# A change to a kernel

A Trainium2 kernel in raw Bass. Each change is traced through the code before it is run; then its result is given, and at the end why.

## The inputs

From the reference program:

~~~python
D_MODEL = 1024
BATCH = 1
SEQ = 512
DEPTH = 2
HEAD_DIM = 64
D_MIX = D_MODEL
DN_HEADS = 6
DN_WIDTH = DN_HEADS * HEAD_DIM
FX_HEADS = 6
FX_WIDTH = FX_HEADS * HEAD_DIM
POOL_GROUPS = 4
POOL_WIDTH = D_MIX - DN_WIDTH - FX_WIDTH
POOL_GROUP_DIM = POOL_WIDTH // POOL_GROUPS
POOL_WINDOWS = (2, 4, 8, 16)
CONV_WIDTH = 4
DN_CHUNK = 64
FX_BLOCK = 128
D_FF = 2816
N_EXPERTS = 8
TOP_K = 2
D_FF_EXPERT = 1536
N_DENSE = (DEPTH + 1) // 2
N_MOE = DEPTH // 2
EPS = 1e-6
N_IN = 4 * DN_WIDTH + 2 * DN_HEADS + 3 * FX_WIDTH + FX_HEADS + POOL_WIDTH
F32 = jnp.float32
DEPTH_2 = 1
CHUNK = 64
N_MEM = 256
A_HEADS = 8
A_HEAD_DIM = 64
A_WIDTH = A_HEADS * A_HEAD_DIM
DECAY_LORA = 64
AAA_LORA = 64
GATE_LORA = 128
LNX_EPS = 64e-5
B_BLOCKS = 8
B_WIDTH = 512
B_BLOCK_DIM = B_WIDTH // B_BLOCKS
B_CONV = 4
LRU_C = 8.0
X_HEADS = 4
X_HEAD_DIM = D_MODEL // X_HEADS
FFN_CONV = 3
NORM_EPS = 1e-6
RWKV_COLS = 3 * A_WIDTH + DECAY_LORA + AAA_LORA + GATE_LORA
_drawn_inputs = setup_inputs
def setup_inputs(seed=0):
    out = dict(first_inputs(seed))
    for name, value in second_inputs(seed + 1).items():
        if name != "x":
            out[name + "_2"] = value
    return out
def setup_inputs(seed=0):
    import zlib
    import numpy as np
    out = dict(_drawn_inputs(seed))
    spreads = {}
    factors = {'fx_qnorm': 3.849,
     'fx_knorm': 3.444,
     'b_in_2': 2.725,
     'k_k_2': 8.0,
     'k_a_2': 3.254,
     'lnx_g_2': 4.09,
     'lnx_b_2': 8.0,
     'conv_b_b_2': 3.892,
     'b_rg_a_2': 8.0,
     'b_rg_x_2': 8.0,
     'norm_x_g_2': 8.0,
     'norm_mem_g_2': 7.849,
     'ffn_conv_b_2': 33.618,
     'norm_ffn_g_2': 8.0}
    for name, (base, spread) in spreads.items():
        noise = np.random.default_rng([zlib.crc32(name.encode()), seed]).standard_normal(out[name].shape)
        drawn = base * np.exp(spread * noise) if base else spread * noise
        out[name] = __import__('jax').numpy.asarray(drawn.astype(out[name].dtype))
    for name, factor in factors.items():
        out[name] = (out[name] * factor).astype(out[name].dtype)
    return out
~~~

## The kernel

This version passes the check below. Parts that the changes do not touch are left out, as marked.

~~~python
import math
from contextlib import ExitStack
import concourse.bass as bass
from concourse import mybir
F32 = mybir.dt.float32
F32R = mybir.dt.float32r
ALU = mybir.AluOpType
ACT = mybir.ActivationFunctionType
AX = mybir.AxisListType
P = 128
T = 512
D = 1024
# ... lines 13 to 18 left out
BANK = 512
# ... lines 20 to 33 left out
class Phase(ExitStack):
# ... lines 35 to 37 left out
    def sb(self, name, shape, dt=F32):
        self.tensors += 1
        return self.enter_context(self.nc.sbuf_tensor(f"{self.what}_{self.tensors}_{name}", shape, dt))
    def banks(self, n=8):
        return self.enter_context(self.nc.psum_tensor(f"{self.what}_psum", [P, n, BANK], F32))
# ... lines 43 to 89 left out
def setup_phase(m, persist):
    nc = m.nc
    rows = row_params(m)
    total = sum(len(names) * n for names, _, n, _, _ in rows)
    stages = -(-total // P)
    m.early = Early(m, EARLY_AT)
    m.ident = persist.sb("ident", [P, P])
    m.ones = persist.sb("ones", [P, P])
    m.pair_ones = persist.sb("pair_ones", [P, P])
    m.params = persist.sb("params", [P, stages * P])
    m.xT = persist.sb("xT", [P, DT, T])
    m.eps = persist.sb("eps", [P, 1])
    m.eye = persist.sb("eye", [P, CH])
    m.hi_at = -(-nc.sbuf_base // 32) * 32
    m.act_hi = persist.sb("act_hi", [P, DT, T], F32R)
    m.lo_at = -(-nc.sbuf_base // 32) * 32
    m.act_lo = persist.sb("act_lo", [P, DT, T], F32R)
    mask_buffers(m, persist)
    with Phase(m, "setup") as ph:
        stage = ph.sb("stage", [P, stages, P])
        xs = ph.sb("xs", [P, TT, D])
        ps = ph.banks()
# ... lines 112 to 118 stand in the diff
                m.columns[name] = at + v * n
            done = 0
            while done < len(names) * n:
                k = min(len(names) * n - done, P - at % P)
                for o in (0, HD) if twice else (0,):
                    places.append((at // P, at % P, k, o, width, src[done:done + k, :]))
                at += k
                done += k
        @block.gpsimd
        def _(pool):
            pool.memset(stage[:, :, :], 0.0).then_inc(zeroed, 1)
            pool.memset(m.ident[:, :], 0.0).then_inc(const, 1)
            pool.memset(m.ones[:, :], 1.0).then_inc(const, 1)
            pool.memset(m.eps[:, :], EPS).then_inc(const, 1)
            pool.memset(m.pair_ones[:, :], 0.0).then_inc(const, 1)
            pool.wait_ge(const, 4)
            pool.memset(m.pair_ones[0:HD, 0:HD], 1.0).then_inc(const, 1)
            pool.memset(m.pair_ones[HD:P, HD:P], 1.0).then_inc(const, 1)
            pool.wait_ge(const, 6)
            pool.affine_select(out=m.ident[:, :], in_=m.ident[:, :], compare_op=ALU.not_equal, fill=1.0, base=0,
                               pattern=[[-1, P]], channel_multiplier=1).then_inc(const, 1)
# ... lines 140 to 181 left out
    def __init__(self, m, ph, ps, x, gain, hi, lo, n=T, full=None, rstd=None, keep=None):
# ... lines 183 to 335 left out
        self.after, self.tiles_a_group = after, tiles_a_group
# ... lines 337 to 358 left out
        with eng.Fori(int(peel), pairs) as i:
            for k in range(2):
                body(i, k)
    if groups % 2:
        body(pairs, 0)
def dense_phase(m, make_jobs, what="dense", first=None, then=None, slot_size=SLOT):
    nc = m.nc
    with Phase(m, what) as ph:
        raw = [ph.sb(f"raw{s}", [P, slot_size]) for s in range(2)]
        w_hi = [ph.sb(f"w_hi{s}", [P, slot_size], F32R) for s in range(2)]
        w_lo = [ph.sb(f"w_lo{s}", [P, slot_size], F32R) for s in range(2)]
        ps = ph.banks()
        landed = [[ph.sem(f"landed{s}{q}") for q in range(2)] for s in range(2)]
        first = first and first(ph, ps[:, 7:8])
        rounded, split, full, taken = (ph.sem(s) for s in ("rounded", "split", "full", "taken"))
        if first:
            part_rounded, part_split = ph.sem("part_rounded"), ph.sem("part_split")
        jobs = make_jobs(ph, ps, first)
        jobs, aside = jobs if isinstance(jobs, tuple) else (jobs, None)
        assert all(job.kt * job.nf * P <= slot_size for job in jobs)
# ... lines 379 to 385 stand in the diff
        for job in jobs:
            group0.append(g)
            land0.append([list(x) for x in at])
            for r in range(job.groups):
                for q in range(2):
                    at[(g + r) % 2][q] += 16 * job.loads[q]
            job.taken, job.base = taken, 2 + g
            g += job.groups
        def place(j, i, k):
            job = jobs[j]
            slot = (group0[j] + k) % 2
            return slot, i * 2 + (group0[j] + k), [
                i * (16 * job.loads[q]) + (land0[j][slot][q] + 16 * job.loads[q] * (k // 2 + 1)) for q in range(2)]
        def bank(j, k):
            return 4 * ((group0[j] + k) % 2)
        def is_early(j, i, k):
            return j == 0 and k == 0 and isinstance(i, int) and i == 0
        def raw_view(j, i, k, q):
            if q == 0 and is_early(j, i, k):
                return m.early.view(jobs[0].kt, jobs[0].heads * P)
# ... lines 406 to 697 left out
    m.before = persist.sb("before", [P, CH])
# ... lines 699 to 738 left out
            keep(m.level[half, l, :], 0, [[-2 * b, blocks], [0, 2], [0, b]], 1)
            keep(m.level[half, l, :], b - 1, [[2 * b, blocks], [0, 2], [0, b]], -1)
        step(pool.memset(mask.rearrange("p (j h b) -> p j h b", h=2, b=b)[:, :, 0, :], 0.0))
    step(pool.memset(m.causal[:, :], 0.0))
    keep(m.causal[:, :], 0, [[-1, P]], 1, fill=-1e30)
class Rule:
    pass
def chunk_phase(m, r):
    nc = m.nc
    H, pairs = r.heads, r.heads // 2
    L = 6
    with Phase(m, "chunk") as ph:
        nt, nb, x, xt, p1 = (ph.sb(n, [P, pairs, 2, TT, CH]) for n in ("nt", "nb", "x", "xt", "p1"))
        ak, qk = p1, x
        z = r.b_t.rearrange("p j (k t n) -> p j k t n", k=2, t=TT)
        ps = ph.banks()
        formed, masked = ph.sem("formed"), ph.sem("masked")
        raw_b, raw_k = ph.sem("raw_b"), ph.sem("raw_k")
        swapped, nt_swapped = ph.sem("swapped"), ph.sem("nt_swapped")
        p1_full, p1_kept, x_full, xt_full, x_new, xt_new = (
# ... lines 759 to 765 stand in the diff
        eight = lambda mask: mask.unsqueeze(1).unsqueeze(1).to_broadcast([P, 2, TT, CH])
        def raw(b, w):
            return ps[:, b:b + 2, w * TT * CH:(w + 1) * TT * CH].rearrange("p k (t n) -> p k t n", t=TT)
        def at_two(b, out, bank, t):
            return ps[rows(out), b + bank, t * CH:(t + 1) * CH]
        def one(b):
            return ps[:, b, :].rearrange("p (k t n) -> p k t n", k=2, t=TT)
        def at(b, out, k, t):
            return ps[rows(out), b, (k * TT + t) * CH:(k * TT + t + 1) * CH]
        by_chunk = ([(k, half, t) for t in range(TT) for k, half in ((0, 0), (1, 1))] +
                    [(k, half, t) for t in range(TT) for k, half in ((0, 1), (1, 0))])
        by_head = [(k, half, t) for t in range(TT) for half in range(2) for k in range(2)]
        by_half = [(k, half, t) for t in range(TT) for k in range(2) for half in range(2)]
        n_forms = 4
        def step_of(l, p):
            return l * pairs + p + 1
        def from_1(l, p):
            return (l - 1) * pairs + p + 1
        @block.gpsimd
        def _(pool):
# ... lines 786 to 925 left out
                    first_level(p - 1)
            first_level(pairs - 1)
            for l in range(1, L):
                for p in range(pairs):
                    if l < L - 1:
                        dve.wait_ge(x_full, from_1(l, p))
                        dve.wait_ge(x_new, step_of(l - 1, p))
                        dve.tensor_tensor(x[:, p], x[:, p], one(4 + (from_1(l, p) - 1) % 2), ALU.add).then_inc(x_new, 1)
                    dve.wait_ge(xt_full, from_1(l, p))
                    dve.wait_ge(xt_new, step_of(l - 1, p))
                    dve.tensor_tensor(xt[:, p], xt[:, p], one(6 + (from_1(l, p) - 1) % 2), ALU.add).then_inc(xt_new, 1)
            for p in range(pairs):
                dve.wait_ge(tz_full, p + 1)
                dve.tensor_copy(r.tz_tok[:, :, p * P:(p + 1) * P].rearrange("p t (k d) -> p k t d", k=2),
                                one(4 + p)).then_inc(tz_kept, 1)
def scan_and_read_phase(m, r, then):
    nc = m.nc
    pairs = r.heads // 2
    with Phase(m, "scan") as ph:
        ps = ph.banks()
# ... lines 946 to 952 stand in the diff
            return ps[rows(k), 4 + p, at:at + CH]
        @block.sync
        def _(sp):
            m.early.load(sp, then)
        @block.tensor
        def _(pe):
            def across(c, p, k):
                return pe.matmul(read_place(p, k, c), r.states[rows(k), c, p, :], r.r_t[rows(k), p, c * CH:(c + 1) * CH], start=False,
                          stop=False, skip_group_check=True)
            def within(c, p, k):
                t, o = c // 2, (c % 2) * CH
                return pe.matmul(read_place(p, k, c), r.u_tok[o:o + CH, t, p * P + k * HD:p * P + (k + 1) * HD],
                                 r.qb[o:o + CH, p, k, t, :], start=c == 0, stop=c == NCH - 1, skip_group_check=True)
            for c in range(NCH):
                t, o = c // 2, (c % 2) * CH
                if c:
                    pe.wait_ge(s_new, c + 1)
                    for k in range(2):
                        for p in range(pairs):
                            last = pe.matmul(ps[o:o + CH, k, p * HD:(p + 1) * HD], r.w_t[rows(k), p, c * CH:(c + 1) * CH],
# ... lines 973 to 1025 left out
                dve.wait_ge(full, p + 1)
                y = r.y_t[:, p, :].rearrange("p (t h n) -> p h t n", t=TT, h=2)
                new = ps[:, 4 + p, :].rearrange("p (h t n) -> p h t n", h=2, t=TT)
                dve.tensor_tensor(y, y, new, ALU.add).then_inc(kept, 1)
def turn_part(m, ph, ps, pairs, n=T, banks=8):
    nt = n // P
    tiles = [(src, dst, tile) for src, dst, k in pairs for tile in range(k)]
    turned, kept = ph.sem("turned"), ph.sem("kept")
    def tensor(pe):
        for k, (src, _, tile) in enumerate(tiles):
            if k >= banks:
                pe.wait_ge(kept, k - banks + 1)
            for t in range(nt):
                last = pe.transpose(ps[:, k % banks, t * P:(t + 1) * P], src[:, tile, t * P:(t + 1) * P], m.ident[:, :])
            last.then_inc(turned, 1)
    def vector(dve):
        for k, (_, dst, tile) in enumerate(tiles):
            dve.wait_ge(turned, k + 1)
            dve.tensor_copy(dst[:, :, tile * P:(tile + 1) * P],
                            ps[:, k % banks, 0:n].rearrange("p (t n) -> p t n", t=nt)).then_inc(kept, 1)
    return Part(tensor=tensor, vector=vector)
# ... lines 1047 to 1053 stand in the diff
        @block.vector
        def _(dve):
            turn.vector(dve)
def plain_job(m, w, first, groups, nf, dst, hi=None, lo=None, **more):
    def load(g):
        return two_loads(k_major(w), g * (nf * P) + first, nf)
    def dve(eng, g, b, n):
        size = more.get("n", T)
        view, norm = more["ps"][:, b:b + nf, 0:size], more.get("norm")
        if norm is None:
            return eng.tensor_copy(dst[:, bass.ds(g * nf, nf), :], view)
        return eng.tensor_tensor(dst[:, bass.ds(g * nf, nf), :], view, norm.times(view, nf), ALU.mult)
    return Job(groups, nf, load, hi if hi is not None else m.act_hi, lo if lo is not None else m.act_lo, dve, n=more.get("n", T))
def add_job(m, w, ps, nf=2):
    def load(g):
        return two_loads(k_major(w), g * (nf * P), nf)
    def dve(eng, g, b, n):
        dst = m.xT[:, bass.ds(g * nf, nf), :]
        return eng.tensor_tensor(dst, dst, ps[:, b:b + nf, :], ALU.add)
    return Job(DT // nf, nf, load, m.act_hi, m.act_lo, dve)
class Trio:
    def __init__(self, sources, evict):
        self.sources, self.evict = sources, evict
HALF = DT // 2
COLS = 3 * P
def woven_phase(m, what, make_groups, first, make_aside):
    nc = m.nc
    with Phase(m, what) as ph:
        ph.sb("before_weights", [P, 96])
        raw = [m.early.view(HALF, COLS)] + [ph.sb(f"raw{s}", [P, HALF, COLS]) for s in range(1, 3)]
        w_hi = [ph.sb(f"w_hi{s}", [P, HALF, COLS], F32R) for s in range(2)]
        w_lo = [ph.sb(f"w_lo{s}", [P, HALF, COLS], F32R) for s in range(2)]
        ps = ph.banks()
        landed = [ph.sem(f"landed{s}") for s in range(3)]
        norm = first(ph, ps[:, 7:8])
        norm.weights_before = {1: 0, 4: 1}
        rounded, split, full, taken = (ph.sem(s) for s in ("rounded", "split", "full", "taken"))
        part_rounded, part_split = ph.sem("part_rounded"), ph.sem("part_split")
# ... lines 1092 to 1098 stand in the diff
        early_landed = m.early.sent
        landed_by, total = [], [0, 0, 0]
        for h, (g, _) in enumerate(halves):
            total[h % 3] += 16 * len(groups[g].sources) if h else 0
            landed_by.append(total[h % 3])
        @block.sync
        def _(sp):
            aside.sync(sp)
            for h, (g, k) in enumerate(halves):
                if h == 0:
                    continue
                if h >= 3:
                    sp.wait_ge(split, h - 2)
                at = 0
                for src in groups[g].sources:
                    width = src.shape[2]
                    sp.dma_start(raw[h % 3][:, :, at:at + width], src[:, k * HALF:(k + 1) * HALF, :]).then_inc(landed[h % 3], 16)
                    at += width
                assert at == COLS
        @block.gpsimd
        def _(pool):
# ... lines 1120 to 1227 left out
def dn_aside(m, ph, ps, taken, l, mix, s, r, fx):
# ... lines 1229 to 1242 left out
        ph.sem(n) for n in ("tap", "conv", "silu", "squared", "summed", "logged", "rooted", "normed"))
    (fsquared, fsummed, flogged, frooted, fnormed) = (
        ph.sem(n) for n in ("fsquared", "fsummed", "flogged", "frooted", "fnormed"))
    g_act, g_dve, rows_done, spread, made, turned, kept = (
        ph.sem(n) for n in ("g_act", "g_dve", "rows_done", "spread", "made", "turned", "kept"))
# ... lines 1248 to 1253 left out
    def gpsimd(pool):
# ... lines 1255 to 1264 left out
        pool.memset(r.lhs_rows[0:HD, :], 0.0).then_inc(rows_done, 1)
        pool.wait_ge(consts, CONSTS)
        pool.wait_ge(rows_done, 1)
        pool.memset(r.rhs_rows[:, :], 0.0).then_inc(rows_done, 1)
        pool.wait_ge(rows_done, 2)
        pool.memset(fx.k_even[HD:P, :], 0.0).then_inc(rows_done, 1)
        pool.wait_ge(rows_done, 3)
        pool.memset(r.lhs_rows[R, :], 1.0).then_inc(rows_done, 1)
        pool.memset(r.rhs_rows[32:38, :], 1.0).then_inc(rows_done, 1)
        pool.memset(r.rhs_rows[F, :], 1.0).then_inc(rows_done, 1)
        pool.memset(fx.k_even[96:102, :], 1.0).then_inc(rows_done, 1)
        for o in range(0, P, 32):
            pool.tensor_copy(r.row_of_head[o:o + 32, :], m.ident[o:o + 32, o:o + 6]).then_inc(rows_done, 1)
        if l == 0:
            pool.wait_ge(rows_done, 11)
            make_masks(m, pool, masks_done)
        pool.wait_ge(g_dve, 4)
        pool.tensor_scalar(r.lhs_rows[32:38, :], g[R, :], -1.0, None, ALU.mult).then_inc(rows_done, 1)
        pool.tensor_copy(r.rhs_rows[R, :], g[R, :]).then_inc(rows_done, 1)
        pool.wait_ge(f_dve, 3)
        pool.tensor_scalar(fx.k_even[F, :], kb[F, 2], -1.0, None, ALU.mult).then_inc(rows_done, 1)
        pool.tensor_copy(r.rhs_rows[96:102, :], kb[F, 2]).then_inc(rows_done, 1)
        pool.wait_ge(rows_done, ROWS)
        pool.tensor_scalar(fx.q_even[HD:P, :], r.rhs_rows[HD:P, :], r.row_of_head[HD:P, 0:1], None, ALU.mult).then_inc(rows_done, 1)
    ROWS = 15
    CONSTS = 1 + 8 + sum(win - 1 for _, _, win in groups)
    def taps_of(act, w):
        act.wait_ge(taken, w + 2)
        for t in range(3 * w, 3 * w + 3):
            act.activation(cv[:, t, :], dn[:, t, :], ACT.Identity, scale=col(m, f"dn_conv_{l}_3", t)).then_inc(tap, 1)
    def silu_of(act, w):
        for t in range(3 * w, 3 * w + 3):
            act.wait_ge(conv, 9 * w + 6 + t % 3 + 1)
            act.activation(cv[:, t, :], cv[:, t, :], ACT.Silu).then_inc(silu, 1)
    def squares_of(act, w):
        for t in range(3 * w, 3 * w + 3):
            act.wait_ge(silu, t + 1)
            act.activation((sq_q, sq_k)[w][:, t % 3, :], cv[:, t, :], ACT.Square).then_inc(squared, 1)
    def keep(act, n, dst, p, bank=7):
        act.wait_ge(turned, n)
        act.activation(dst[:, :, p * P:(p + 1) * P], ps[:, bank, :].rearrange("p (t n) -> p t n", t=TT), ACT.Copy).then_inc(kept, 1)
    def head_log(act, w, t):
        act.wait_ge(fsummed, 3 * w + t + 1)
        act.activation((fsq_q, fsq_k)[w][:, t, :], ps[:, 3, :], ACT.Ln, scale=(1.0, 1.0 / HD)[w],
                       bias=(eps_q, m.eps)[w][:, 0:1]).then_inc(flogged, 1)
    def scalar(act, h):
        if h == 1:
            act.wait_ge(taken, 1)
# ... lines 1313 to 1447 left out
    def vector(dve, h):
# ... lines 1449 to 1487 left out
        if h in (10, 11, 12):
            if h == 10:
                dve.wait_ge(g_act, 7)
                dve.wait_ge(rows_done, ROWS)
# ... lines 1492 to 1581 left out
        ph.sem(s) for s in ("v_turned", "v_kept", "even_copied", "even_own", "odd_own", "odd_keys"))
    scored, causal, topped, exped, inverse, normed, turned, kept, out_full, out_kept = (
        ph.sem(s) for s in ("scored", "causal", "topped", "exped", "inverse", "normed", "turned", "kept", "out_full", "out_kept"))
# ... lines 1585 to 1713 left out
    part.exped, part.kept, part.out_kept, part.PIECES, part.PAIRS = exped, kept, out_kept, PIECES, H // 2
    return part
def dn_core_phase(m, layer, r, fx, ready, then):
    nc = m.nc
    pairs, L = 3, 6
    with Phase(m, "core") as ph:
        nt, nb, x, xt, p1 = (ph.sb(n, [P, pairs, 2, TT, CH]) for n in ("nt", "nb", "x", "xt", "p1"))
        held = ph.sb("held", [P, pairs, HD])
        dec = p1
        own = lambda p, k: (x, xt)[k][0:HD, p].rearrange("p k t n -> p (k t n)")
        ps = ph.banks()
        own_0, own_1, own_2, formed, masked = (ph.sem(s) for s in ("own_0", "own_1", "own_2", "formed", "masked"))
        swapped, nt_swapped = ph.sem("swapped"), ph.sem("nt_swapped")
        raw_n, raw_d, raw_q = (ph.sem(s) for s in ("raw_n", "raw_d", "raw_q"))
        low, exped = ph.sem("low"), ph.sem("exped")
        p1_full, p1_kept, x_full, xt_full, x_new, xt_new = (
            ph.sem(s) for s in ("p1_full", "p1_kept", "x_full", "xt_full", "x_new", "xt_new"))
        w_full, w_kept, tz_full, tz_kept = (ph.sem(s) for s in ("w_full", "w_kept", "tz_full", "tz_kept"))
        u_full, u_new, s_full, s_dec, s_new = (ph.sem(s) for s in ("u_full", "u_new", "s_full", "s_dec", "s_new"))
        begun, y_full, y_kept = (ph.sem(s) for s in ("begun", "y_full", "y_kept"))
# ... lines 1734 to 1740 stand in the diff
        eight = lambda mask: mask.unsqueeze(1).unsqueeze(1).to_broadcast([P, 2, TT, CH])
        def one(b):
            return ps[:, b, :].rearrange("p (k t n) -> p k t n", k=2, t=TT)
        def at(b, out, k, t):
            return ps[rows(out), b, (k * TT + t) * CH:(k * TT + t + 1) * CH]
        def two(b):
            return ps[:, b:b + 2, 0:TT * CH].rearrange("p k (t n) -> p k t n", t=TT)
        def at_two(b, out, which, t):
            return ps[rows(out), b + which, t * CH:(t + 1) * CH]
        by_chunk = ([(k, half, t) for t in range(TT) for k, half in ((0, 0), (1, 1))] +
                    [(k, half, t) for t in range(TT) for k, half in ((1, 0), (0, 1))])
        by_head = [(k, half, t) for t in range(TT) for half in range(2) for k in range(2)]
        by_half = [(k, half, t) for t in range(TT) for k in range(2) for half in range(2)]
        order = [(l, p) for l in range(1, L) for p in range(pairs)]
        def step_of(l, p):
            return l * pairs + p + 1
        def from_1(l, p):
            return (l - 1) * pairs + p + 1
        LEVELS = len(order)
        SCAN = LEVELS + pairs
# ... lines 1761 to 2051 left out
def mixer(m, l, then, route=None):
# ... lines 2053 to 2164 left out
def route_phase(m, route, x_tok, x_rows, place, lists, table, slots, spare, piece):
# ... lines 2166 to 2168 left out
    with Phase(m, "route") as ph:
        h, acc = route.h, route.ring[:, 0, :]
        w = m.early.view(DT, E)
        w_landed = m.early.sent
        w_hi, w_lo = ph.sb("w_hi", [P, DT, E], F32R), ph.sb("w_lo", [P, DT, E], F32R)
        root_tok = ph.sb("root_tok", [P, TT])
        by_expert = ph.sb("by_expert", [E, T])
        logits, prob, chosen = (ph.sb(n, [P, TT, E]) for n in ("logits", "prob", "chosen"))
        top = ph.sb("top", [P, TT])
        above, ties, lower = (ph.sb(n, [P, TT, E, E]) for n in ("above", "ties", "lower"))
        ints, more_ints = ph.sb("ints", [P, P], mybir.dt.int32), ph.sb("more_ints", [P, 4, QUAD], mybir.dt.int32)
        rows_i, first_i = ph.sb("rows_i", [P, N], mybir.dt.int32), ph.sb("first_i", [P, 1], mybir.dt.int32)
        own_i = ph.sb("own_i", [P, TT, N], mybir.dt.int32)
        item, expert = ph.sb("item", [P, N]), ph.sb("expert", [P, 1])
        chosen_t, run = ph.sb("chosen_t", [P, T]), ph.sb("run", [P, T])
        tall, wide = ph.sb("tall", [P, T]), ph.sb("wide", [P, 3, N])
        tiles, more, begin, end = (ph.sb(n, [P, 1]) for n in ("tiles", "more", "begin", "end"))
        mine, shift, before = (ph.sb(n, [P, N]) for n in ("mine", "shift", "before"))
        RUN, PROB, NTH, ONE = (slice(32 * q, 32 * q + E) for q in range(4))
        DEEP = 3 * 32 + E
        ps = ph.banks()
        (consts, filled, parts, summed, root, full, by_expert_done, logits_full, centred, exped, turned, kept, stored) = (
            ph.sem(n) for n in ("consts", "filled", "parts", "summed", "root", "full", "by_expert_done", "logits_full", "centred", "exped",
# ... lines 2192 to 2198 stand in the diff
        LIMITS = range(SLOTS, T, SLOTS)
        STEPS, n = {}, 0
        for name, steps in (("prob", 11 + 2 + 2 * TT + 8), ("chosen_t", 1), ("tiles", 2 + 2 * len(LIMITS)), ("wide", 11)):
            n += steps
            STEPS[name] = n
        @block.gpsimd
        def _(pool):
            pool.iota(ints[:, :], [[1, P]], base=1, channel_multiplier=0).then_inc(consts, 1)
            pool.iota(more_ints[:, :, :], [[0, 4], [1, QUAD]], base=P + 1, channel_multiplier=0).then_inc(consts, 1)
            pool.iota(rows_i[:, :], [[1, N]], base=0, channel_multiplier=0).then_inc(consts, 1)
            pool.iota(first_i[:, :], [[0, 1]], base=0, channel_multiplier=1).then_inc(consts, 1)
            pool.iota(own_i[:, :, :], [[P, TT], [0, N]], base=0, channel_multiplier=1).then_inc(consts, 1)
            pool.memset(lower[:, :, :, :], 1.0).then_inc(filled, 1)
            pool.memset(tall[:, :], 0.0).then_inc(filled, 1)
            pool.memset(wide[:, :, :], 0.0).then_inc(filled, 1)
            pool.wait_ge(filled, 3)
            pool.memset(tall[ONE, :], 1.0).then_inc(filled, 1)
            pool.wait_ge(filled, 4)
            pool.affine_select(out=lower[:, :, :, :], in_=lower[:, :, :, :], compare_op=ALU.is_ge, fill=0.0, base=-1,
                               pattern=[[0, TT], [1, E], [-1, E]], channel_multiplier=0).then_inc(filled, 1)
# ... lines 2219 to 2380 left out
def experts_phase(m, x_rows, y_rows, place, lists, table, slots, spare, piece, then):
# ... lines 2382 to 2402 left out
    with Phase(m, "experts") as ph:
# ... lines 2404 to 2408 left out
        w_lo = [ph.sb(f"w_lo{s}", [P, SLOT_A], F32R) for s in range(2)]
        ph.sb("behind_weights", [P, 88])
        pick, slot_weight = ph.sb("pick", [P, TT, PICKED]), ph.sb("slot_weight", [P, 2])
        of_slot, row_of_slot = ph.sb("of_slot", [P, 2, 3]), ph.sb("row_of_slot", [P, 2], mybir.dt.uint32)
        way_back, way_of_slot = ph.sb("way_back", [P, 4]), ph.sb("way_of_slot", [P, 3], mybir.dt.uint32)
        xg_o, h_o, y_o = ph.sb("xg_o", [QUAD, D]), ph.sb("h_o", [P, P]), ph.sb("y_o", [P, 2, P])
        xo, ho = ph.sb("xo", [P, DT, QUAD]), ph.sb("ho", [P, 2 * A, QUAD])
        xg = ph.sb("xg", [P, D])
        xg_hi, xg_lo = ph.sb("xg_hi", [P, DT, P], F32R), ph.sb("xg_lo", [P, DT, P], F32R)
        h = ph.sb("h", [P, BANK])
        ht_hi, ht_lo = ph.sb("ht_hi", [P, 2 * A, P], F32R), ph.sb("ht_lo", [P, 2 * A, P], F32R)
        y = ph.sb("y", [P, D])
        ps = ph.banks()
        landed = [ph.sem(f"landed{s}") for s in range(RING)]
        (rounded, split, used, raw_used, picked, listed, list_kept, rows_asked, xg_turned, xg_rounded, xg_done, weighed, way_step, way_made,
         yo_kept, silu_done, silu_o_done, h_done, h_turned, ht_rounded, ht_done, ho_done, y_kept_first, y_kept_second, y_asked, y_free, all_sent, tile_turned, tile_added) = (
            ph.sem(s) for s in ("rounded", "split", "used", "raw_used", "picked", "listed", "list_kept", "rows_asked", "xg_turned", "xg_rounded",
                                "xg_done", "weighed", "way_step", "way_made", "yo_kept", "silu_done", "silu_o_done", "h_done", "h_turned", "ht_rounded", "ht_done", "ho_done",
                                "y_kept_first", "y_kept_second", "y_asked", "y_free", "all_sent", "tile_turned", "tile_added"))
        rows_landed, y_landed = (nc.alloc_semaphore(f"{n}_{ph.what}") for n in ("rows_landed", "y_landed"))
# ... lines 2429 to 2435 stand in the diff
        lists_of = lambda: ps[:, 3, 0:6].rearrange("p (o c) -> p o c", o=2)
        pieces = y_rows.rearrange("r (c n) -> (r c) n", n=P)
        def items(eng):
            return eng.value_load(table[0:1, ITEM_COLS:ITEM_COLS + 1], min_val=1, max_val=ITEMS)
        @block.sync
        def _(sp):
            def load(i, v, e):
                c = v % U
                for q in range(2):
                    ring = ring_of(2 * v + q)
                    sp.wait_ge(raw_used, i * HALVES + (HALVES + last_use(2 * v + q) + 1))
                    if c < A:
                        dst = raw[ring][:, :].rearrange("p (o k n) -> p o k n", o=1, k=DT // 2)
                        rows = slice(q * (DT // 2), (q + 1) * (DT // 2))
                        sp.dma_start(dst[:, :, :, :], (gate, up)[c % 2][:, bass.ds(e, 1), rows, c // 2 * BANK:(c // 2 + 1) * BANK]
                                     ).then_inc(landed[ring], 16)
                    else:
                        half, part = down_units[c - A]
                        dst = raw[ring][:, 0:SLOT_B // 2].rearrange("p (o k n) -> p o k n", o=1, k=3)
                        rows = slice(3 * q, 3 * q + 3)
# ... lines 2456 to 2807 left out
        ph.sem(s) for s in ("gelu", "out", "landed", "conv", "lam_a", "lam_v", "full", "sig", "v_done", "a_done"))
# ... lines 2809 to 2913 left out
        if n == 0:
            dve.wait_ge(job.biased, N)
        else:
            dve.wait_ge(mixed, sum(len(t) for t in parts[:n]))
        x = rw[:, first:first + count]
        dve.tensor_tensor(d[:, 0:count, 1:T], x[:, :, 0:T - 1], x[:, :, 1:T], ALU.subtract).then_inc(diff, 1)
        dve.tensor_scalar(d[:, 0:count, 0:1], x[:, :, 0:1], -1.0, None, ALU.mult).then_inc(diff, 1)
        dve.wait_ge(diff, 2 * n + 2)
        for tile in tiles:
            dve.scalar_tensor_tensor(out=rw[:, tile, :], in0=d[:, tile - first, :], scalar=col(m, "mu_shift", tile), in1=rw[:, tile, :],
                                     op0=ALU.mult, op1=ALU.add).then_inc(mixed, 1)
    def scalar(act, j, g):
        if (j, g) == (2, 0):
            act.wait_ge(mixed, 2)
            act.activation(rw[:, 13, :], rw[:, 13, :], ACT.Sigmoid).then_inc(curved, 1)
            act.activation(rw[0:HD, 12, :], rw[0:HD, 12, :], ACT.Tanh).then_inc(curved, 1)
    return Part(tensor=lambda pe, j, g, f: None, scalar=scalar, vector=vector, gpsimd=lambda pool: None)
def rg_and_keys_phase(m, px, py, hi, lo, rw, side, lora, ld, a, g, rg_w, gx, mult, kk, b, bonus):
    with Phase(m, "rg") as ph:
        ps = ph.banks()
# ... lines 2934 to 2940 stand in the diff
            side.load(sp, 0)
            side.load(sp, 1)
            for n in range(6):
                side.load(sp, n + 2)
                side.store(sp, n)
            side.store(sp, 6)
        @block.gpsimd
        def _(pool):
            side.weigh(pool)
            for n in range(7):
                side.scale(pool, n)
        @block.tensor
        def _(pe):
            up.tensor(pe)
            side.tensor(pe, ps, 0, range(0, 3))
            for n in range(4):
                rg.tensor(pe, n)
                side.tensor(pe, ps, 0, range(3 + n, 4 + n))
            for n in range(4, 8):
                rg.tensor(pe, n)
# ... lines 2961 to 3086 left out
    scanned, before, a_done, v_done = (ph.sem(s) for s in ("scanned", "before", "a_done", "v_done"))
# ... lines 3088 to 3100 left out
            dve.wait_ge(v_done, n)
        for j in range(N):
            dve.tensor_tensor_scan(run[:, j, :], m.reset[:, :], ld[:, j, :], 0.0, ALU.mult, ALU.add).then_inc(scanned, 1)
        dve.wait_ge(scanned, N)
        dve.tensor_tensor(ld[:, :, :], run[:, :, :], ld[:, :, :], ALU.subtract).then_inc(before, 1)
        dve.wait_ge(a_done, 1)
        step(dve.tensor_tensor(r[:, :, :], r[:, :, :], e[:, :, :], ALU.mult))
        step(dve.tensor_copy(last[:, :, :], e[:, :, CH - 1:T:CH]))
        dve.wait_ge(a_done, 2)
        step(dve.tensor_tensor(kk[:, :, :], kk[:, :, :], ld[:, :, :], ALU.mult))
        dve.wait_ge(a_done, 3)
        step(dve.tensor_tensor(b[:, :, :], b[:, :, :], run[:, :, :], ALU.mult))
        step(dve.tensor_tensor(k[:, :, :], k[:, :, :], run[:, :, :], ALU.mult))
        for j in range(N):
            end = last[:, j, :].unsqueeze(2).to_broadcast([P, NCH, CH])
            step(dve.tensor_tensor(chunks(bd[:, :, :])[:, j], chunks(b[:, :, :])[:, j], end, ALU.mult))
            step(dve.tensor_tensor(chunks(kd[:, :, :])[:, j], chunks(k[:, :, :])[:, j], end, ALU.mult))
    return Part(scalar=scalar, vector=vector, steps=v_done)
def rw_scale_and_turn_phase(m, rw, ld, kk, b, bd, kd, v, r, side):
    N = 4
    with Phase(m, "rw_scale") as ph:
# ... lines 3122 to 3128 stand in the diff
        @block.sync
        def _(sp):
            side.store(sp, 7)
            for q in range(2):
                sp.wait_ge(side.stored[q], 4 * 16)
        @block.gpsimd
        def _(pool):
            side.scale(pool, 7)
        @block.tensor
        def _(pe):
            for n, (src, _, j, steps) in enumerate(tiles):
                if n == N:
                    side.tensor(pe, ps, 7)
                if steps:
                    pe.wait_ge(scale.steps, steps)
                if n >= 6:
                    pe.wait_ge(kept, n - 5)
                for t in range(TT):
                    last = pe.transpose(ps[:, n % 6, t * P:(t + 1) * P], src[:, j, t * P:(t + 1) * P], m.ident[:, :])
                last.then_inc(turned, 1)
        @block.scalar
# ... lines 3150 to 3394 left out
                            last = eng.activation(x, x, ACT.Sigmoid, bias=m.params[:, bass.ds(c, 1)])
                        last.then_inc(sig_a, 1)
                    def act(eng, g, b, n):
                        eng.wait_ge(merged, n)
                        eng.activation(h_hi[:, bass.ds(g * 2, 2), :], ga[:, bass.ds(g * 2, 2), :], ACT.Copy).then_inc(m_hi, 1)
                    x = slice(first, first + 4)
                    job = Job(4, 2, load, m.act_hi[:, x], m.act_lo[:, x], dve, act if second else act_first, kt=4)
                    job.begin = None if second else load_gate
                    job.needs = None if second else lambda pe: pe.wait_ge(aside.lo_done, aside.tiles)
                    return job
                out = add_job(m, i["w_mix_out_2"][0], ps)
                out.hi, out.lo, out.after, out.tiles_a_group = h_hi, h_lo, 2, 2
                return [gate_job(gb, RW + 16), branch_job(i["w_branch_a_2"][0], 0, False),
                        branch_job(i["w_branch_b_2"][0], 4, True), out], aside
            dense_phase(m, jobs, "merge", norm_of(m, "norm_mix_g", h_hi, h_lo, rstd=rstd), first_tile(i["w_cq_2"][0]), 2 * DT * P)
def cross_attention_phase(m, q, k, v_tok, o_t, then):
    nc = m.nc
    H, M = 4, 256
    with Phase(m, "cross") as ph:
        prob, prob_t = ph.sb("prob", [P, 2, TT, M]), ph.sb("prob_t", [P, 2, 2, T])
        top, total = ph.sb("top", [P, 2, TT]), ph.sb("total", [P, 2, TT])
# ... lines 3416 to 3422 stand in the diff
            m.early.load(sp, then)
        @block.tensor
        def _(pe):
            def scores(h):
                for i in range(TT):
                    if h >= 2 and i % 2 == 0:
                        pe.wait_ge(exped, TT * (h - 2) + i + 2)
                    for d in range(2):
                        last = pe.matmul(score(h, i), q[:, 2 * h + d, i * P:(i + 1) * P], k[:, 2 * h + d, :], start=d == 0, stop=d == 1)
                    last.then_inc(scored, 1)
            def turn(h):
                pe.wait_ge(normed, TT * (h + 1))
                for j in range(2):
                    if h:
                        pe.wait_ge(kept, 2 * (h - 1) + j + 1)
                    for i in range(TT):
                        last = pe.transpose(ps[:, 4 + j, i * P:(i + 1) * P], prob[:, h % 2, i, j * P:(j + 1) * P], m.ident[:, :])
                    last.then_inc(turned, 1)
            def out(h):
                pe.wait_ge(kept, 2 * (h + 1))
# ... lines 3443 to 3579 left out
def final_aside(m, last, job):
    def scalar(act, j, group):
        if j == 3 and group:
            act.wait_ge(job.taken, job.base + group)
            for k in (2 * group - 2, 2 * group - 1):
                act.activation(last.sq[:, k, :], m.xT[:, k, :], ACT.Square).then_inc(last.squared, 1)
    def gpsimd(pool):
        for k in range(last.EARLY):
            pool.wait_ge(last.squared, k + 1)
            pool.tensor_scalar(last.h[:, k, :], m.xT[:, k, :], col(m, last.gain, k), None, ALU.mult).then_inc(last.weighted, 1)
            if k:
                if k > 1:
                    pool.wait_ge(last.added, k - 1)
                pool.tensor_tensor(last.sq[:, 0, :], last.sq[:, 0, :], last.sq[:, k, :], ALU.add).then_inc(last.added, 1)
    return Part(tensor=lambda pe, j, group, f: None, vector=lambda dve, j, group: None, scalar=scalar, gpsimd=gpsimd)
def final_phase(m, x, last):
    nc = m.nc
    sq, h = last.sq, last.h
    with Phase(m, "final") as ph:
        root_tok = ph.sb("root_tok", [P, TT])
        rows = ph.sb("rows", [P, TT, D])
# ... lines 3601 to 3607 stand in the diff
        @block.scalar
        def _(act):
            for k in LATE:
                act.activation(sq[:, k, :], x[:, k, :], ACT.Square).then_inc(squared, 1)
            act.wait_ge(summed, 1)
            act.activation(root_tok[:, :], ps[:, 7, 0:TT], ACT.Ln, scale=1.0 / D, bias=m.eps[:, 0:1]).then_inc(root, 1)
            act.wait_ge(root, 1)
            act.activation(root_tok[:, :], root_tok[:, :], ACT.Exp, scale=-0.5).then_inc(root, 1)
            act.wait_ge(root, 2)
            for n in range(0, 2 * TT, 2):
                half, t = pieces[n]
                act.wait_ge(turned, n + 1)
                act.activation(rows[:, t, cols(half)], ps[:, n, :], ACT.Copy, scale=root_tok[:, t:t + 1]).then_inc(copied_even, 1)
        @block.tensor
        def _(pe):
            def turn(n):
                half, t = pieces[n]
                for k in range(4):
                    if t == 0 and 4 * half + k in LATE:
                        pe.wait_ge(weighted, 4 * half + k - last.EARLY + 1)
                    one = pe.transpose(ps[:, n, k * P:(k + 1) * P], h[:, 4 * half + k, t * P:(t + 1) * P], m.ident[:, :])
# ... lines 3629 to 3686 left out
~~~

## The check

Each version is built for the chip and then run in the instruction-level simulator with its race detector on. The run must end, and the outputs must be finite and agree with the reference within bounds. A version can fail by a data race, a semaphore race, a deadlock, NaN or inf, wrong values, a read of memory that it has not written, or a refusal by the build. The simulator fills memory that was never written with NaN and refuses most reads of bytes that still belong to an earlier tile. The race detector takes semaphore waits and drains, with what follows from them, as order. Queue order serves between TensorE's matmuls and transposes, except in the row-tile case below; on another engine it does not order a compute instruction's write after an earlier compute instruction's read, whatever the distance. It also counts as data races, when nothing orders them, two engines on one PSUM bank and 32-partition quadrant, reads included; two matmuls from different row tiles of one tiling mode into one bank and quadrant; and two Pool instructions in which different Q7 cores both read or both write the same 16 partitions, the cores being counted from each operand's start partition. A wait on an engine's compute instruction covers its earlier compute instructions. Most reads of SBUF or PSUM bytes last written under another tensor's name are refused, padding included.

## Change 1, to the kernel above

~~~diff
--- before.py
+++ after.py
@@ -112,7 +112,7 @@
         zeroed, filled, const, masked = ph.sem("zeroed"), ph.sem("filled"), ph.sem("const"), ph.sem("masked")
         x_landed = [ph.sem(f"x_landed{t}") for t in range(TT)]
         turned, copied_even, copied_odd = ph.sem("turned"), ph.sem("copied_even"), ph.sem("copied_odd")
-        block = ph.enter_context(nc.Block())
+        block = ph.enter_context(nc.Block(no_gpsimd_drain=True))
         places, at = [], 0
         for names, src, n, width, twice in rows:
             for v, name in enumerate(names):
@@ -379,7 +379,7 @@
         early_landed = m.early.sent
         ahead = bool(first) and first.weights_ahead
         assert not ahead or jobs[0].groups > 2
-        block = ph.enter_context(nc.Block())
+        block = ph.enter_context(nc.Block(no_gpsimd_drain=True))
         group0, land0 = [], []
         g = 0
         at = [[0, 0], [0, 0]]
@@ -759,7 +759,7 @@
             ph.sem(s) for s in ("p1_full", "p1_kept", "x_full", "xt_full", "x_new", "xt_new"))
         z_full, z_kept, y_full, y_kept = (ph.sem(s) for s in ("z_full", "z_kept", "y_full", "y_kept"))
         w_full, w_kept, tz_full, tz_kept = (ph.sem(s) for s in ("w_full", "w_kept", "tz_full", "tz_kept"))
-        block = ph.enter_context(nc.Block())
+        block = ph.enter_context(nc.Block(no_gpsimd_drain=True))
         rows = lambda k: slice(k * HD, (k + 1) * HD)
         chunk = lambda t, half: slice(t * P + half * CH, t * P + (half + 1) * CH)
         cols = lambda p, k: slice(p * P + k * HD, p * P + (k + 1) * HD)
@@ -946,7 +946,7 @@
         u_full, u_new, s_full, s_dec, s_new, crossed, begun, full, kept = (
             ph.sem(s) for s in ("u_full", "u_new", "s_full", "s_dec", "s_new", "crossed", "begun", "full", "kept"))
         held = ph.sb("held", [P, pairs, HD])
-        block = ph.enter_context(nc.Block())
+        block = ph.enter_context(nc.Block(no_gpsimd_drain=True))
         rows = lambda k: slice(k * HD, (k + 1) * HD)
         def read_place(p, k, c):
             at = (c % 2) * TT * CH + (c // 2) * CH
@@ -1047,7 +1047,7 @@
 def turn_phase(m, pairs, n=T):
     with Phase(m, "turn") as ph:
         turn = turn_part(m, ph, ph.banks(), pairs, n)
-        block = ph.enter_context(m.nc.Block())
+        block = ph.enter_context(m.nc.Block(no_gpsimd_drain=True))
         @block.tensor
         def _(pe):
             turn.tensor(pe)
@@ -1092,7 +1092,7 @@
         parts = [slice(0, P), slice(P, COLS)]
         groups = make_groups(ph, ps, norm)
         aside = make_aside(ph, ps, taken)
-        block = ph.enter_context(nc.Block())
+        block = ph.enter_context(nc.Block(no_gpsimd_drain=True))
         halves = [(g, k) for g in range(len(groups)) for k in range(2)]
         N = len(halves)
         bank = lambda g: 4 * (g % 2)
@@ -1734,7 +1734,7 @@
         weighed, squared, summed, logged, rounded, split = (
             ph.sem(s) for s in ("weighed", "squared", "summed", "logged", "rounded", "split"))
         attention = forget_attention_part(m, ph, ps, r, fx, masked)
-        block = ph.enter_context(nc.Block())
+        block = ph.enter_context(nc.Block(no_gpsimd_drain=True))
         rows = lambda k: slice(k * HD, (k + 1) * HD)
         chunk = lambda t, half: slice(t * P + half * CH, t * P + (half + 1) * CH)
         cols = lambda p, k: slice(p * P + k * HD, p * P + (k + 1) * HD)
@@ -2192,7 +2192,7 @@
                                 "turned", "kept", "stored"))
         v_done, t_full, prob_kept, nth_full, ended, made = (
             ph.sem(n) for n in ("v_done", "t_full", "prob_kept", "nth_full", "ended", "made"))
-        block = ph.enter_context(nc.Block())
+        block = ph.enter_context(nc.Block(no_gpsimd_drain=True))
         pieces = [(t, half) for t in range(TT) for half in range(2)]
         RING = 5
         LATE = range(route.EARLY, DT)
@@ -2429,7 +2429,7 @@
         back_landed = [[ph.sem(f"back_landed{c}{t}") for t in range(TT)] for c in range(2)]
         rows_in = [[raw[ring][:, :].rearrange("p (t n) -> p t n", t=2)[:, t, :] for ring in rings for t in range(2)]
                    for rings in ((ring_of(12), ring_of(13)), (ring_of(15), ring_of(16)))]
-        block = ph.enter_context(nc.Block())
+        block = ph.enter_context(nc.Block(no_gpsimd_drain=True))
         four = lambda bank: ps[:, bank, :].rearrange("p (a n) -> p a n", a=4)
         turned_o = lambda: ps[:, 5, 0:P].rearrange("p (c s) -> p c s", c=4)
         turned_x = lambda: ps[:, 3, 0:DT * QUAD].rearrange("p (k s) -> p k s", k=DT)
@@ -2934,7 +2934,7 @@
         up = lora_part(m, ph, ps, rw, ld, a, g, lora)
         rg = rg_part(m, ph, ps, px, py, hi, lo, rg_w, gx, mult, up.steps)
         keys = KeysPart(m, ph, ps, rw, a, kk, b, bonus)
-        block = ph.enter_context(m.nc.Block())
+        block = ph.enter_context(m.nc.Block(no_gpsimd_drain=True))
         @block.sync
         def _(sp):
             rg.sync(sp)
@@ -3122,7 +3122,7 @@
         ps = ph.banks()
         scale = rw_scale_part(m, ph, rw, ld, kk, b, bd, kd, r.last)
         turned, kept = ph.sem("turned"), ph.sem("kept")
-        block = ph.enter_context(m.nc.Block())
+        block = ph.enter_context(m.nc.Block(no_gpsimd_drain=True))
         tiles = [(v, r.v_tok, j, 0) for j in range(N)] + [(kk, r.a_tok, j, 3) for j in range(N)]
         for j in range(N):
             tiles += [(bd, r.bd_tok, j, 5 + 2 * j + 1), (kd, r.kd_tok, j, 5 + 2 * j + 2)]
@@ -3416,7 +3416,7 @@
         ps = ph.banks()
         scored, topped, exped, inverse, normed, turned, kept, out_full, out_kept = (
             ph.sem(s) for s in ("scored", "topped", "exped", "inverse", "normed", "turned", "kept", "out_full", "out_kept"))
-        block = ph.enter_context(nc.Block())
+        block = ph.enter_context(nc.Block(no_gpsimd_drain=True))
         score = lambda h, i: ps[:, 2 * (h % 2) + i // 2, (i % 2) * M:(i % 2 + 1) * M]
         @block.sync
         def _(sp):
@@ -3601,7 +3601,7 @@
         ps = ph.banks()
         squared, weighted, added, summed, root, turned, copied_even, copied_odd, stored = (
             ph.sem(s) for s in ("squared", "weighted", "added", "summed", "root", "turned", "copied_even", "copied_odd", "stored"))
-        block = ph.enter_context(nc.Block())
+        block = ph.enter_context(nc.Block(no_gpsimd_drain=True))
         pieces = [(half, t) for half in range(2) for t in range(TT)]
         cols = lambda half: slice(half * BANK, (half + 1) * BANK)
         LATE = range(last.EARLY, DT)
~~~

### Trace

1. The diff makes one edit at thirteen places: `nc.Block()` becomes `nc.Block(no_gpsimd_drain=True)`. No buffer, bank, shape, index or wait count changes.
- Line 112: `setup_phase`; Pool writes `stage`, `ident`, `ones`, `eps`, `pair_ones`; `zeroed`, `const`.
- Line 379: `dense_phase`; Pool parts of asides, `final_aside` among them.
- Line 759: `chunk_phase`; a Pool section.
- Line 946: `scan_and_read_phase`.
- Line 1047: `turn_phase`; TensorE and VectorE only.
- Line 1092: `woven_phase`; Pool section with `dn_aside`, `rows_done`, masks.
- Line 1734: `dn_core_phase`.
- Line 2192: `route_phase`; iotas and memsets, `consts`, `filled`.
- Line 2429: `experts_phase`; `rows_landed`, `y_landed`.
- Line 2934: `rg_and_keys_phase`; `side.weigh`, `side.scale`.
- Line 3122: `rw_scale_and_turn_phase`; `side.scale(pool, 7)`.
- Line 3416: `cross_attention_phase`.
- Line 3601: `final_phase`.

2. What goes with the flag? By its name, the drain of the Pool engine at the end of each block. The Trainium skill does not say how a block ends. The Trainium skill's page "PSUM — Partial Sum Buffer" states that a sequencer instruction waits only until earlier instructions are dispatched, while a drain waits until the engine is idle. A barrier signal from the Pool sequencer with neither a drain nor a covering wait before it is therefore no completion signal. The check names waits and drains as order. The question in each phase: does another engine wait on the last Pool instruction, or does its result cross the block's end on the drain alone? A wait on an engine's compute instruction covers its earlier compute instructions, so only the tail matters.

3. `setup_phase`. `zeroed` goes to 1 after the `stage` memset. `const` counts: `ident` 1, `ones` 2, `eps` 3, `pair_ones` 4. `pool.wait_ge(const, 4)` matches. The two diagonal blocks bring 5 and 6, `pool.wait_ge(const, 6)` matches, and `affine_select` on `m.ident` brings 7. A wait for `const` at 7 by any reader of `ident` would cover all seven writes. The rest of the phase (lines 140 to 181) is left out, so the tail of this Pool section is undecided.

4. `dense_phase` with `final_aside`. For each k below `last.EARLY`, Pool waits `last.squared` at k+1 and writes `last.h[:, k, :]`, raising `last.weighted`. From k = 1 it adds `last.sq[:, k, :]` into `last.sq[:, 0, :]`, raising `last.added`.
- k = 0: wait `squared` 1, `weighted` 1.
- k = 1: wait `squared` 2, `weighted` 2, `added` 1.
- k = 2: `pool.wait_ge(last.added, 1)`, then `added` 2.
- Last trip, k = EARLY−1: waits `added` at EARLY−2, raises it to EARLY−1.

`scalar` squares tiles 2·group−2 and 2·group−1. A job with DT // 2 groups has four if DT is D/P = 8; groups 1 to 3 then give tiles 0 to 5, which suggests EARLY = 6, with `weighted` ending at 6 and `added` at 5. The definition of `EARLY` is left out.

5. Who waits for those last increments inside the aside? The part is returned with `tensor=lambda pe, j, group, f: None` and `vector=lambda dve, j, group: None`. `scalar` waits only on `job.taken`. Pool's own waits reach `added` at EARLY−2, which covers the add of trip EARLY−2 and what preceded it. The write of `last.h[:, EARLY-1, :]` and the last add into `last.sq[:, 0, :]` come after that add, and no printed line waits on them. Whether `dense_phase` puts further Pool work with a waited semaphore behind `aside.gpsimd` lies in lines left out.

6. The readers in `final_phase`. It binds `sq, h = last.sq, last.h` and makes new semaphores `squared, weighted, added` through `ph.sem`; these are other objects than `last.weighted` and `last.added`. `turn(n)` transposes `h[:, 4 * half + k, t * P:(t + 1) * P]` and waits only `if t == 0 and 4 * half + k in LATE`, on the new `weighted` at `4 * half + k - last.EARLY + 1`.
- n = 0, half 0, t 0: tiles 0 to 3, with EARLY = 6 none in `LATE`, no wait.
- n = 4, half 1, t 0: tiles 4 and 5 without a wait, tile 6 waits 1, tile 7 waits 2.
- n = 7, half 1, t 3: no wait.

The count starting at 1 for the first late tile shows that the early tiles are not counted on the new `weighted`. Tile EARLY−1 is read before any wait on `weighted` for a late tile. The Pool write of that tile and the TensorE read are joined in the printed lines by the end of the dense block alone, and its Pool drain is the one removed. Lines 3629 onward, where `turn` is called, are left out.

7. `woven_phase` with `dn_aside`. `rows_done`: three zero memsets give 1, 2, 3; four memsets of ones give 7; four copies into `row_of_head` give 11, matching `pool.wait_ge(rows_done, 11)`. Four more writes give 15, matching `ROWS = 15`. The last instruction, `pool.tensor_scalar(fx.q_even[HD:P, :], ...)`, raises it to 16. The printed VectorE wait is `dve.wait_ge(rows_done, ROWS)`, value 15, met before that write ends. `fx` is handed to `dn_core_phase` and `forget_attention_part(m, ph, ps, r, fx, masked)`, in another block, which does not receive `rows_done`. No printed line waits for 16, so `fx.q_even[HD:P, :]` crosses the boundary without a semaphore. This phase belongs to the mixer, far earlier than step 6. The reader of `q_even` and the rest of the woven Pool section are left out.

8. `route_phase`. Five iotas give `consts` 5. `filled` runs 3, wait 3, 4, wait 4, and the `affine_select` on `lower` gives 5. These are tensors of the phase; their readers' waits are left out.

9. `rg_and_keys_phase` and `rw_scale_and_turn_phase`. Pool scales pieces 0 to 6, SP stores pieces 0 to 5 in the loop and `side.store(sp, 6)` last. In the second, `side.scale(pool, 7)` pairs with `side.store(sp, 7)` and `sp.wait_ge(side.stored[q], 4 * 16)`: eight stores, four a semaphore, 64. If the store waits for its scale, that line closes the tail; the body of `store` is left out.

10. `turn_phase` has no Pool section in its printed body, so nothing is left in flight there. `scan_and_read_phase`, `cross_attention_phase`, `chunk_phase`, `dn_core_phase` and `experts_phase` print no Pool instruction; their Pool tails are undecided.

11. Semaphores. A trailing increment, `rows_done` to 16, may now be in flight when the phase releases its semaphores. The Trainium skill does not say how a released semaphore is cleared or reused, so a semaphore race at a boundary is possible but does not follow from a printed line.

12. Weighing. Space, operands and wait counts are unchanged, so a refusal, a deadlock or a changed formula does not follow. Two Pool writes cross a block boundary with no printed wait: `fx.q_even[HD:P, :]` (step 7), met first, and `last.h` with `last.sq[:, 0, :]` (steps 5 and 6). Both lack order on every schedule once the drain is gone, as far as the printed lines show. The semaphore fault of step 11 ranks below, since it rests on unseen handling. A pass needs unseen waits, or a block end that still orders Pool compute. The forecast is a data race between a late Pool write and a read in the next phase.

Verdict before the run: it fails with a data race (chance of passing: 33 in 100).

### Result

The version failed with a semaphore race.

~~~text
SemaphoreRace: Pool (I-1674) clears semaphore 145:rows_done_proj_5_33 from 16 to 0 but is not ordered after these increments of it, which may then land after it:
  Pool (I-439) (incremented it to 16)
~~~

## Trying a fix

Steps 7 and 11 found it: `rows_done_proj_5_33`, increment I-439 to 16, clear I-1674. Pool must wait for `ROWS + 1` itself. Steps 5 and 6 show the same slip in `final_aside`, as far as the printed lines go; restoring the drain of `dense_phase` also covers left-out asides, likely the one behind `route.EARLY`.

~~~diff
--- before.py
+++ after.py
@@ -380,5 +380,5 @@
         ahead = bool(first) and first.weights_ahead
         assert not ahead or jobs[0].groups > 2
-        block = ph.enter_context(nc.Block(no_gpsimd_drain=True))
+        block = ph.enter_context(nc.Block())
         group0, land0 = [], []
         g = 0
@@ -1287,4 +1287,5 @@
         pool.wait_ge(rows_done, ROWS)
         pool.tensor_scalar(fx.q_even[HD:P, :], r.rhs_rows[HD:P, :], r.row_of_head[HD:P, 0:1], None, ALU.mult).then_inc(rows_done, 1)
+        pool.wait_ge(rows_done, ROWS + 1)
     ROWS = 15
     CONSTS = 1 + 8 + sum(win - 1 for _, _, win in groups)
~~~

The message names sixteen as the last value, so Pool's wait for `ROWS + 1` is reachable and puts the clear and the crossing write of `fx.q_even` behind completion. The drain in `dense_phase` closes the early tiles of `last.h` and the adds. No space or existing count changes. The remaining risk is a hidden Pool tail in `route_phase`, `dn_core_phase` or `experts_phase`, whose sections are largely left out; a pass is somewhat likelier than not. Chance of passing: 62 in 100.

The patched version passed the check.

The run confirms that the patched version passes; it was not run on a chip. The wait for `ROWS + 1` cures the reported fault. "Pool must wait for `ROWS + 1` itself" is stricter than the rule: the increment has only to be ordered before the clear, and a restored drain at the end of that block would also do it. The hunk in `dense_phase` was not tested alone: "Steps 5 and 6 show the same slip" is not shown by a run, and the aside behind `route.EARLY` is a guess at left-out lines. That hunk may add more order than needed, and it gives up the change in that block, where Pool's tail is drained again.

## Why change 1 failed

The deciding rule comes from the message: a clear must be ordered after every earlier increment, and for an increment on a compute instruction a later place in Pool's own queue is not that order. The highest printed waits ask for one less than the last count. Before the change, the Pool drain at the end of the `woven_phase` block protected these lines. What a late increment would do on a chip is unsettled, as that was not run.

The trace in hindsight. Steps 7 and 11 found the instruction, and the counts in steps 3, 4, 7 and 8 hold. Step 12 misranked it: "The semaphore fault of step 11 ranks below, since it rests on unseen handling." The data race it preferred also rested on unseen lines, since the reader of `q_even` is not printed. The printed code shows `rows_done` made by `ph.sem` inside the phase, with its last increment above every printed wait, and the check lists a semaphore race as a failure. Step 2 had put the question too narrowly: it asked only for another engine's wait and for results that cross the block's end. A wait by Pool itself also orders the increment, as the patch shows, and the semaphore's clear needs that order as well.

"Both lack order on every schedule" overstated steps 5 and 6. No run reported a fault at `final_aside`, and lines left out may order its writes. The patched version restores the drain there, so its pass does not decide the point. The forecast `q_even` race was not run on its own either; the added wait orders that write as well.

To carry over. When a block's Pool drain is removed, compare the final count of each semaphore that Pool raises with the highest wait on it. A last increment that nothing orders before that semaphore's later clear, neither a wait on it, nor one on a later Pool instruction, nor a drain, races with the clear, and this can be met before any read of the data it guards.
